# A change to a kernel

A Trainium2 kernel in raw Bass. Each change is traced through the code before it is run; then its result is given, and at the end why.

## The inputs

From the reference program:

~~~python
D_MODEL = 1024
BATCH = 1
SEQ = 512
DEPTH = 1
D_CONV = D_MODEL
CONV_A_WIDTH = 31
D_RNN = 1536
N_RNN_HEADS = 16
RNN_HEAD_DIM = D_RNN // N_RNN_HEADS
CONV_B_WIDTH = 4
LRU_C = 8.0
D_FF = 4 * D_MODEL
EPS = 1e-6
SPLITS = (D_CONV, D_CONV, D_RNN, D_RNN, D_MODEL, D_MODEL)
D_IN = sum(SPLITS)
DEPTH_2 = 2
N_A_LAYERS = DEPTH_2 // 2
N_B_LAYERS = DEPTH_2 - N_A_LAYERS
HGRN_EXPAND = 128
HGRN_HEADS = D_MODEL // HGRN_EXPAND
HGRN_DK = HGRN_EXPAND
HGRN_DV = D_MODEL // HGRN_HEADS
HGRN_CHUNK = 64
MLA_HEADS = 16
MLA_NOPE = 128
MLA_ROPE = 64
MLA_V = 128
MLA_Q_LORA = 256
MLA_KV_LORA = 256
ROPE_THETA = 10000.0
QBLOCK = 128
D_FF_2 = 4 * D_MODEL
_drawn_inputs = setup_inputs
def setup_inputs(seed=0):
    out = dict(first_inputs(seed))
    for name, value in second_inputs(seed + 1).items():
        if name != "x":
            out[name + "_2"] = value
    return out
def setup_inputs(seed=0):
    import zlib
    import numpy as np
    out = dict(_drawn_inputs(seed))
    spreads = {}
    factors = {'g_mix': 4.281,
     'conv_a_b': 2.858,
     'ln_g': 5.279,
     'ln_b': 6.024,
     'b_rg_a': 8.0,
     'b_rg_x': 8.0,
     'g_mlp': 2.754,
     'hgrn_norm_2': 3.411,
     'hgrn_g_norm_2': 4.615,
     'mla_norm_2': 8.0,
     'mla_q_norm_2': 8.0,
     'kv_in_norm_2': 8.0,
     'kv_norm_2': 8.0,
     'final_norm_2': 8.806,
     'mlp_norm_2': 3.877}
    for name, (base, spread) in spreads.items():
        noise = np.random.default_rng([zlib.crc32(name.encode()), seed]).standard_normal(out[name].shape)
        drawn = base * np.exp(spread * noise) if base else spread * noise
        out[name] = __import__('jax').numpy.asarray(drawn.astype(out[name].dtype))
    for name, factor in factors.items():
        out[name] = (out[name] * factor).astype(out[name].dtype)
    return out
~~~

## The kernel

This version passes the check below. Parts that the changes do not touch are left out, as marked.

~~~python
from contextlib import ExitStack
import numpy as np
import concourse.bass as bass
from concourse import mybir
P = 128
T = 512
TB = T // P
D = 1024
KD = D // P
HALF = T // 2
D_RNN = 1536
RT = D_RNN // P
# ... lines 13 to 21 left out
LEVELS = (64, 32, 16, 8, 4, 2, 1)
# ... lines 23 to 56 left out
    _at += 6 if _kind == "band" else 2
Z_TILES = _at
FIRST = {}
_at = 0
for _name, _n in CHUNKS:
# ... lines 62 to 68 stand in the diff
SEVEN = {}
UP = {}
for _n in MLPS:
    for _v in range(32):
        if _v % 8 < 4:
# ... lines 74 to 83 left out
def build_program(nc, a, out):
    ctx = ExitStack()
    with ctx:
        top = [nc.sbuf_base + (-nc.sbuf_base) % 32]
        def place(name, shape, dt, at=None):
            size = int(np.prod(shape[1:])) * (1 if dt == U8 else 4)
# ... lines 90 to 92 left out
            return nc.alloc_sbuf_tensor_at(name, list(shape), dt, offset=where), where
# ... lines 94 to 100 left out
        ident, _ = place("ident", [P, P], F32)
# ... lines 102 to 124 left out
        M, _ = place("M", [P, KD, T], F32, S + 40 * TILE + XBR_MORE)
        PAD = TAPS_A - 1
        UPAD, _ = place("UP", [P, 2, PAD + T], F32, a_tmp)
        VH, _ = place("VH", [P, 3, T], F32R, S + 32 * TILE + XBR_MORE)
        VL, _ = place("VL", [P, 3, T], F32R, S + 35 * TILE + XBR_MORE)
        BC, _ = place("BC", [P, T], F32R, a_rst)
        BL, _ = place("BL", [P, T], F32R, a_rst + TILE)
# ... lines 132 to 151 left out
        tiles_of = [
            ("HR", [P, T], F32),
            ("HZ", [P, T], F32), ("HQ", [P, T], F32), ("HK", [P, T], F32), ("HF", [P, T], F32),
            ("HGATE", [P, 2, T], F32),
            ("HVF", [P, T], F32), ("HV", [P, 2, TB, P], F32),
# ... lines 157 to 170 stand in the diff
        KN, _ = place("KN", [P, 4, T], F32, base)
        QN, _ = place("QN", [P, 4, T], F32, base + 4 * TILE)
        VT, _ = place("VT", [P, TB, 512], F32, base + 8 * TILE)
        TRIANGLE = TB * (TB + 1) // 2 * P
        PM, _ = place("PM", [P, 2, TRIANGLE], F32, base + 12 * TILE)
# ... lines 176 to 199 left out
        ps = ctx.enter_context(nc.psum_tensor("ps", [P, 8, T], F32))
# ... lines 201 to 211 left out
        def s_(name):
            if name not in S_:
                S_[name] = sem(name)
            return S_[name]
# ... lines 216 to 220 left out
            "qr_done": ("ml_done", KD), "qr_raw": ("ul_done", KD), "qr_mm": ("u_done", KD),
            "vt_done": ("x_fm", KD), "qn_mm": ("xc_sq", KD), "vt_mm": ("xc_add", KD - 1),
        }
        taken_after_mixer = {
            "sums_made": ("x_turned", 8), "sums_hi": ("xu_hi", 8), "sums_lo": ("xu_lo", 8), "x_gained": ("ma_done", 8),
# ... lines 226 to 231 stand in the diff
        def ff_sem(name):
            return ff(name)[0]
        def att(name, value):
            return s_(taken_over[name][0]), value + taken_over[name][1]
# ... lines 236 to 262 left out
        def dcol(name, k):
            return vec[:, bass.ds(k + COLUMN[name], 1)]
# ... lines 265 to 298 left out
        def norm_dve(dve, n, gain, between):
            for k in range(KD + 1):
# ... lines 301 to 307 left out
                if k >= 1:
                    dve.wait_ge(*at(n, "hi", k))
                    dve.tensor_tensor(XL[:, k - 1], tmp[:, 2 + (k - 1) % 2], XH[:, k - 1].bitcast(F32),
                                      ALU.subtract).then_inc(sig(n, "lo"), 1)
        def scaled_act(act, n, k, ready, gain, off=0, xh=XH):
            act.wait_ge(*ready)
            act.activation(xh[:, k], X[:, k], ACT.Copy, scale=col(gain, off + k)).then_inc(sig(n, "hi"), 1)
# ... lines 315 to 322 left out
        def scaled_dve(dve, n, k, gain, off=0, xh=XH, xl=XL):
            dve.wait_ge(*at(n, "hi", k + 1))
            dve.scalar_tensor_tensor(xl[:, k], X[:, k], col(gain, off + k), xh[:, k].bitcast(F32), ALU.mult,
                                     ALU.subtract).then_inc(sig(n, "lo"), 1)
# ... lines 327 to 339 left out
        def _(sp):
            sp.dma_start(ident[:], a["ident"]).then_inc(ident_in, 16)
# ... lines 342 to 542 left out
        def _(act):
# ... lines 544 to 581 left out
            ev = s_("z_evac")
# ... lines 583 to 688 left out
            def sum_act(st, chunks, n, gain, off=0, xh=XH, begun=0):
# ... lines 690 to 696 left out
                for k in range(KD):
                    act.activation(XG[k // 4][:, k % 4], X[:, k], ACT.Copy, scale=col(gain, off + k))\
                        .then_inc(ff_sem("x_gained"), 1)
# ... lines 700 to 707 left out
            def sums_hi(n, blocks):
                for j in blocks:
                    act.wait_ge(*ff("sums_made", 4 * MLPS.index(n) + j + 1))
                    act.activation(BLOCKS[n][0][:, j], SUM2[:, j % 2], ACT.Copy).then_inc(ff_sem("sums_hi"), 1)
# ... lines 712 to 718 left out
            def t_high(n, v, which):
                s = v % 2
                act.wait_ge(*ff("t_made", 3 * SEVEN[n, v] + 3))
                if which == 0:
                    act.activation(WTH[:, s, 0:2], ps[:, 4:6], ACT.Copy).then_inc(ff_sem("t_hi"), 1)
                elif which == 1:
                    act.activation(corner(w_hi, s), as_tiles(ps[:, 6]), ACT.Copy).then_inc(ff_sem("t_hi"), 1)
                else:
                    act.activation(WTH[:, s, 2], ps[:, 7], ACT.Copy).then_inc(ff_sem("t_hi"), 1)
            def keep_part(n, v, which):
                w, bank = SEVEN[n, v], 2 * (v % 2)
                act.wait_ge(*ff("part_done", 3 * w + which + 1))
                if which == 0:
                    act.wait_ge(*ff("u_y", y_before(n, v)))
                    act.wait_ge(*ff("sums_lo", 4 * MLPS.index(n) + 3))
                    act.activation(SN[:, 2], ps[:, bank, 0:HALF], ACT.Copy).then_inc(ff_sem("part_kept"), 1)
                elif which == 1:
                    act.activation(SN[:, 0:2].rearrange("p a t -> p (a t)"), ps[:, bank + 1], ACT.Copy)\
                        .then_inc(ff_sem("part_kept"), 1)
                else:
                    act.activation(SN[:, 3], ps[:, bank, 0:HALF], ACT.Copy).then_inc(ff_sem("part_kept"), 1)
            def f_high(n, v):
                u = UP[n, v]
                act.wait_ge(*ff("u_f", u + 1))
                act.activation(FH[:, 2 * (u % 4):2 * (u % 4) + 2], f_of(u), ACT.Copy).then_inc(ff_sem("u_fh"), 1)
            def mlp_act(n, after):
# ... lines 745 to 767 left out
                if n == "mlp0":
                    act.dma_start(HE[:, 0:2].rearrange("p l t -> p (l t)")[:, 0:MASK_COLUMNS], a["level_masks"])\
                        .then_inc(consts_in, 16)
                    act.dma_start(reset[:], a["reset"]).then_inc(consts_in, 16)
# ... lines 772 to 782 left out
            def after_mlp0(k):
                act.wait_ge(*at("mlp0", "dn", 28 + k + 1))
                act.activation(XH[:, k], X[:, k], ACT.Copy, scale=small[:, 48 + k:49 + k]).then_inc(sig("n_hg", "hi"), 1)
# ... lines 786 to 793 left out
            for n in range(2):
# ... lines 795 to 798 left out
                act.activation(FR[:] if n == 0 else rst[:, 1], rst[:, n], ACT.Exp, scale=-0.5).then_inc(s_("f_r"), 1)
            c = FIRST["hg"]
            split_hi(c + 2, 0)
            def gates_act(h, first=False, split=None):
                act.wait_ge(s_("h_f0"), h + 1)
                act.activation(HF[:], HF[:], ACT.Sigmoid).then_inc(s_("hf_sg"), 1)
                act.wait_ge(s_("hf_sg"), h + 1)
                act.activation(HF[:], HF[:], ACT.Identity, scale=small[:, bass.ds(h + 112, 1)],
                               bias=small[:, bass.ds(h + 88, 1)]).then_inc(s_("hf_f"), 1)
                if split is not None:
                    split()
                if not first:
                    act.wait_ge(s_("h_g"), 8 * h - 7)
                    act.wait_ge(s_("h_qk"), 14 * h)
                act.wait_ge(s_("hf_f"), h + 1)
                act.activation(HK[:], HF[:], ACT.Identity, scale=-1.0, bias=ones[:, 0:1]).then_inc(s_("hk_done"), 1)
                act.wait_ge(s_("h_q0"), h + 1)
                act.activation(HQ[:], HZ[:], ACT.Silu).then_inc(s_("hq_done"), 1)
            def out_gate_act(h, n):
                act.wait_ge(s_("h_g0"), h + 1)
                act.activation(HGATE[:, n], HGATE[:, n], ACT.Silu).then_inc(s_("hg_done"), 1)
            def decays_act(h, n, first=False):
                act.preload_act_table_set(LN_EXP)
                act.wait_ge(s_("hf_done"), h + 1)
                act.activation(HF[:], HF[:], ACT.Ln).then_inc(s_("h_ln"), 1)
                act.wait_ge(s_("h_scan"), h + 1)
                act.activation(HEB[:, n], HF[:], ACT.Exp).then_inc(s_("h_eb"), 1)
                act.wait_ge(s_("h_kd_arg"), h + 1)
                act.activation(HKD[:, n], HKD[:, n], ACT.Exp).then_inc(s_("h_kd_e"), 1)
# ... lines 828 to 835 stand in the diff
            def root_out(h):
                act.wait_ge(s_("h_mean"), h + 1)
                act.activation(rst[:, 0], ps[:, 7], ACT.Ln, bias=col("eps"), scale=1.0 / P).then_inc(s_("h_ms"), 1)
                act.wait_ge(s_("h_ms"), h + 2)
                act.activation(rst[:, 1], rst[:, 0], ACT.Exp, scale=-0.5).then_inc(s_("h_inv"), 1)
            def out_act(h):
                act.wait_ge(s_("h_t2"), h + 1)
                act.activation(OH[:, bass.ds(h, 1)], tmp[:, 1:2], ACT.Copy).then_inc(s_("oh_done"), 1)
            def head_act(h, n, more=True, first=False):
                if not first:
                    root_out(h - 1)
                if not first:
                    split_hi(2 * h + c + 3, 1)
                    out_act(h - 1)
                if more and not first:
                    split_hi(2 * h + c + 4, 0)
                act.wait_ge(s_("h_vt"), h + 1)
                act.activation(HV[:, n].rearrange("p b v -> p (b v)"), ps[:, 5], ACT.Copy).then_inc(s_("h_v"), 1)
                act.wait_ge(s_("h_kt"), h + 1)
                act.activation(HKT[:].rearrange("p b d -> p (b d)"), ps[:, 7, 0:384], ACT.Copy).then_inc(s_("h_kt_c"), 1)
                if more:
                    gates_act(h + 1, split=(lambda: split_hi(2 * h + c + 4, 0)) if first else None)
                out_gate_act(h, n)
                if more:
                    decays_act(h + 1, 1 - n)
# ... lines 861 to 866 stand in the diff
            decays_act(0, 0, first=True)
            head_act(0, 0, first=True)
            with act.Fori(0, HEADS_H // 2 - 1) as i:
                for n in range(2):
# ... lines 871 to 891 left out
            def small_rest(n, W, hi):
# ... lines 893 to 896 left out
                for k in range(2):
                    act.wait_ge(*at(n, "t", k + 1))
                    act.activation(hi[:, k], W[:, 2 + k], ACT.Copy).then_inc(sig(n, "hi"), 1)
# ... lines 900 to 908 left out
            def queries_act(i, heads):
                for h in heads:
# ... lines 911 to 914 left out
                    act.activation(QN[:, h], ps[:, h], ACT.Copy, scale=SCALE).then_inc(att("qn_done", 0)[0], 1)
            def rope_act(i, p):
                act.wait_ge(*att("qr_mm", 2 * i + p + 1))
                act.activation(QRAW[:, p], ps[:, 7], ACT.Copy, scale=SCALE).then_inc(att("qr_raw", 0)[0], 1)
            def values_out(i, blocks):
                for b in blocks:
# ... lines 921 to 924 left out
                    act.activation(VT[:, b], ps[:, 4 + b], ACT.Copy).then_inc(att("vt_done", 0)[0], 1)
            def head_group(i, more=True):
                for h in range(4):
                    act.wait_ge(halves, half_at(2 * i + c + 1, 0))
                    act.activation(KN[:, h], ps[:, h], ACT.Copy).then_inc(att("kn_done", 0)[0], 1)
# ... lines 930 to 938 left out
                def turned(h, blocks):
                    for b in blocks:
                        act.wait_ge(*att("a_pt", 16 * i + 4 * h + b + 9))
                        act.wait_ge(*att("a_pv", 4 * i + h + 1))
                        act.activation(PT[:, rows(b)], ps[:, 4 + b % 2, 0:(b + 1) * P], ACT.Copy).then_inc(att("a_ptc", 0)[0], 1)
                def out_hi(h):
                    act.wait_ge(*att("a_pv", 4 * i + h + 2))
                    act.activation(AH[:, bass.ds(4 * i + h, 1)], ps[:, 6:7], ACT.Copy).then_inc(att("ah_done", 0)[0], 1)
# ... lines 947 to 977 left out
            def rows_act(half):
                for b in range(TB):
                    act.wait_ge(s_("rows_turned"), TB * half + b + 1)
                    act.activation(y_half(b, half), ps[:, LAST_BANKS[1][b]], ACT.Copy).then_inc(s_("rows_kept"), 1)
# ... lines 982 to 1009 left out
        def _(dve):
# ... lines 1011 to 1074 left out
            ev = s_("z_evac")
# ... lines 1076 to 1122 left out
            def gate_input(i):
# ... lines 1124 to 1128 left out
                for j in range(3):
                    dve.wait_ge(s_("vh_done"), 3 * i + j + 1)
                    low = BL[:] if j == 1 else VL[:, j]
# ... lines 1132 to 1254 left out
            def sums(n, j):
                made = 4 * MLPS.index(n)
# ... lines 1257 to 1264 left out
                first, second, op = ((a21, a22, ALU.add), (SUM2[:, 0], a11, ALU.subtract), (a11, a21, ALU.subtract),
                                     (a12, SUM2[:, 1], ALU.subtract))[j]
                dve.tensor_tensor(SUM2[:, j % 2], first, second, op).then_inc(ff_sem("sums_made"), 1)
            def sums_low(n, j):
                dve.wait_ge(*ff("sums_hi", 4 * MLPS.index(n) + j + 1))
                dve.tensor_tensor(BLOCKS[n][1][:, j], SUM2[:, j % 2], BLOCKS[n][0][:, j].bitcast(F32), ALU.subtract)\
                    .then_inc(ff_sem("sums_lo"), 1)
            def t_make(n, v, which):
                s, c, w = v % 2, FIRST[n] + v, SEVEN[n, v]
                r = raw8(s)
                dve.wait_ge(*ff("t_lo", 3 * w - 2 + which))
                if which == 0:
# ... lines 1277 to 1281 left out
                    dve.tensor_tensor(ps[:, 4:6].rearrange("p j (k n) -> p j k n", n=P),
                                      r[:, :, P:2 * P].rearrange("p (j k) n -> p j k n", j=2),
                                      r[:, 0:4].rearrange("p k (j n) -> p j k n", j=2), ALU.subtract)\
                        .then_inc(ff_sem("t_made"), 1)
                elif which == 1:
                    dve.wait_ge(*ff("t_made", 3 * w + 1))
                    dve.tensor_tensor(as_tiles(ps[:, 6]), r[:, 4:8, P:2 * P], as_tiles(ps[:, 4]), ALU.subtract)\
                        .then_inc(ff_sem("t_made"), 1)
                else:
                    dve.wait_ge(*ff("t_made", 3 * w + 2))
                    dve.tensor_tensor(as_tiles(ps[:, 7]), r[:, 4:8, 0:P], as_tiles(ps[:, 6]), ALU.subtract)\
                        .then_inc(ff_sem("t_made"), 1)
            def t_low(n, v, which):
                s = v % 2
                dve.wait_ge(*ff("t_hi", 3 * SEVEN[n, v] + which + 1))
                if which == 0:
                    dve.tensor_tensor(WTL[:, s, 0:2], ps[:, 4:6], WTH[:, s, 0:2].bitcast(F32), ALU.subtract)\
                        .then_inc(ff_sem("t_lo"), 1)
                elif which == 1:
                    dve.tensor_tensor(corner(w_lo, s), as_tiles(ps[:, 6]), corner(w_hi, s).bitcast(F32), ALU.subtract)\
                        .then_inc(ff_sem("t_lo"), 1)
                else:
                    dve.tensor_tensor(WTL[:, s, 2], ps[:, 7], WTH[:, s, 2].bitcast(F32), ALU.subtract)\
                        .then_inc(ff_sem("t_lo"), 1)
            def y_and_f(n, v):
                u, bank = UP[n, v], 2 * (v % 2)
                dve.wait_ge(halves, half_at(FIRST[n] + v, 1))
                dve.wait_ge(*ff("u_f", u))
                if (n, v) in SEVEN:
                    dve.wait_ge(*ff("part_kept", 3 * SEVEN[n, v] + 3))
                    a_ = ps[:, bank:bank + 1, 0:HALF].to_broadcast([P, 2, HALF])
                    dve.tensor_tensor(tmp[:, 0:2, 0:HALF], ps[:, bank:bank + 2, HALF:T], SN[:, 2:4], ALU.add)\
                        .then_inc(ff_sem("u_y"), 1)
                    dve.tensor_tensor(tmp[:, 0:2, HALF:T], a_, SN[:, 0:2], ALU.add).then_inc(ff_sem("u_y"), 1)
                else:
                    dve.tensor_scalar(tmp[:, 0:2], ps[:, bank:bank + 2], 0.0, None, ALU.max).then_inc(ff_sem("u_y"), 2)
                dve.wait_ge(*ff("u_y", 2 * u + 2))
                dve.wait_ge(*ff("u_fl", u))
                if (n, v) in SEVEN:
                    dve.scalar_tensor_tensor(f_of(u), tmp[:, 0:2], 0.0, tmp[:, 0:2], ALU.max, ALU.mult)\
                        .then_inc(ff_sem("u_f"), 1)
                else:
                    dve.tensor_tensor(f_of(u), ps[:, bank:bank + 2], tmp[:, 0:2], ALU.mult).then_inc(ff_sem("u_f"), 1)
            def f_low(n, v):
                u = UP[n, v]
                dve.wait_ge(*ff("u_fh", u + 1))
                dve.tensor_tensor(FL[:, 6:8], f_of(u), FH[:, 6:8].bitcast(F32), ALU.subtract).then_inc(ff_sem("u_fl"), 1)
            scaled = [0]
            def down_scaled(dst, root):
                dve.tensor_tensor(dst, dst, root, ALU.mult).then_inc(ff_sem("d_scaled"), 1)
                scaled[0] += 1
                dve.wait_ge(*ff("d_scaled", scaled[0]))
            def mlp_dve(n, after):
                c = FIRST[n]
                root = rst[:, 0:1] if n == "mlp2" else rst[:, 1:2]
                def finish(v):
# ... lines 1338 to 1342 left out
                    if v == 4:
                        dve.wait_ge(*at("n_" + n, "inv", 1))
                        dve.tensor_tensor(root, rst[:, 1:2], rst[:, 1:2], ALU.mult).then_inc(ff_sem("root_2"), 1)
                        dve.wait_ge(*ff("root_2", MLPS.index(n) + 1))
# ... lines 1347 to 1387 left out
            dve.tensor_tensor(small[:, 80:88], col("hgrn_lb_logits_2", 0, 8), col("hgrn_lb_logits_2", 8, 8), ALU.subtract)\
                .then_inc(s_("f_gain"), 1)
            def after_mlp0(k):
                dve.wait_ge(*at("n_hg", "hi", k + 1))
                dve.scalar_tensor_tensor(XL[:, k], X[:, k], small[:, 48 + k:49 + k], XH[:, k].bitcast(F32), ALU.mult,
                                         ALU.subtract).then_inc(sig("n_hg", "lo"), 1)
                if k == 0:
                    return
                for n, acc in enumerate((HZ, HF)):
# ... lines 1397 to 1399 left out
                    dve.tensor_tensor(acc[:], acc[:] if k >= 2 else tmp[:, 2 * n], tmp[:, 2 * n + k % 2], ALU.add)\
                        .then_inc(s_("f_add"), 1)
            dve.wait_ge(s_("f_gain"), 1)
            mlp_dve("mlp0", after_mlp0)
# ... lines 1404 to 1414 stand in the diff
            fr = chain
            dve.wait_ge(s_("f_r"), 1)
            dve.wait_ge(s_("f_mm"), 2)
            fr.put(dve.tensor_tensor(rst[:, 1], ps[:, 6], FR[:], ALU.mult))
            fr.wait()
            dve.tensor_tensor(rst[:, 1], rst[:, 1], FR[:], ALU.mult).then_inc(s_("f_sums"), 1)
            dve.wait_ge(s_("f_r"), 2)
            fr.put(dve.tensor_tensor(HR[:], FR[:], rst[:, 1], ALU.mult))
# ... lines 1423 to 1425 left out
            def gates_dve(h):
                dve.wait_ge(halves, half_at(2 * h + c, 1))
                dve.tensor_tensor(HZ[:], ps[:, 0], HR[:], ALU.mult).then_inc(s_("h_q0"), 1)
                dve.tensor_tensor(HF[:], ps[:, 1], HR[:], ALU.mult).then_inc(s_("h_f0"), 1)
# ... lines 1430 to 1446 stand in the diff
                    st = ps[:, 7, b_ * P:(b_ + 1) * P]
                    if b_ == 0:
                        dve.tensor_copy(HS[:, 0], st).then_inc(s_("h_s"), 1)
                    else:
                        dve.wait_ge(s_("h_s"), 3 * h + b_)
                        dve.scalar_tensor_tensor(HS[:, b_], HS[:, b_ - 1], HEB[:, n, b_ * P + P - 1:b_ * P + P], st,
                                                 ALU.mult, ALU.add).then_inc(s_("h_s"), 1)
            def floor_dve(h):
                dve.wait_ge(s_("hk_done"), h + 1)
                dve.tensor_scalar(HF[:], HF[:], 2.0 ** -64, None, ALU.max).then_inc(s_("hf_done"), 1)
            def scan_dve(h):
                dve.wait_ge(s_("h_ln"), h + 1)
                dve.tensor_tensor_scan(HF[:], reset[:], HF[:], 0.0, ALU.mult, ALU.add).then_inc(s_("h_scan"), 1)
            def to_end_dve(h, n):
                dve.wait_ge(s_("h_scan"), h + 1)
                b4 = HF[:].rearrange("p (c t) -> p c t", t=P)
                last = b4[:, :, P - 1:P].to_broadcast([P, TB, P])
                dve.tensor_tensor(HKD[:, n].rearrange("p (c t) -> p c t", t=P), last, b4, ALU.subtract)\
                    .then_inc(s_("h_kd_arg"), 1)
            def decays_dve(h, levels):
                for l in levels:
                    m = LEVELS[l]
                    bv = HF[:].rearrange("p (g u t) -> p g u t", u=2, t=m)
                    ev = HE[:, l].rearrange("p (g u t) -> p g u t", u=2, t=m)
                    ref = bv[:, :, 0, m - 1:m].to_broadcast([P, T // (2 * m), m])
                    dve.tensor_tensor(ev[:, :, 0], ref, bv[:, :, 0], ALU.subtract).then_inc(s_("h_arg"), 1)
                    dve.tensor_tensor(ev[:, :, 1], bv[:, :, 1], ref, ALU.subtract).then_inc(s_("h_arg"), 1)
            def rest_dve(h, n):
                dve.wait_ge(halves, half_at(2 * h + c + 1, 1))
                dve.tensor_tensor(HVF[:], ps[:, 3], HR[:], ALU.mult).then_inc(s_("h_vf"), 1)
                dve.tensor_tensor(HGATE[:, n], ps[:, 2], HR[:], ALU.mult).then_inc(s_("h_g0"), 1)
            def keys_to_end_dve(h, n):
                dve.wait_ge(s_("h_kd_e"), h + 1)
                dve.tensor_tensor(HKD[:, n], HKD[:, n], HK[:], ALU.mult).then_inc(s_("h_kd"), 1)
            def decayed_dve(h, n, levels=range(len(LEVELS)), last=True):
                dve.wait_ge(s_("hq_done"), h + 1)
                for l in levels:
                    m = LEVELS[l]
                    ev = HE[:, l].rearrange("p (g u t) -> p g u t", u=2, t=m)
                    qv = HQ[:].rearrange("p (g u t) -> p g u t", u=2, t=m)
                    kv = HK[:].rearrange("p (g u t) -> p g u t", u=2, t=m)
                    dve.wait_ge(s_("h_e"), 7 * h + l + 1)
                    dve.tensor_tensor(ev[:, :, 0], ev[:, :, 0], kv[:, :, 0], ALU.mult).then_inc(s_("h_qk"), 1)
                    dve.tensor_tensor(ev[:, :, 1], ev[:, :, 1], qv[:, :, 1], ALU.mult).then_inc(s_("h_qk"), 1)
                if not last:
                    return
                dve.wait_ge(s_("h_eb"), h + 1)
                dve.tensor_tensor(HQD[:, n], HQ[:], HEB[:, n], ALU.mult).then_inc(s_("h_qd"), 1)
            def keep_dve(s):
                dve.wait_ge(lo_done, FIRST["hwo"] + s + 3)
                for half, w in enumerate((w_hi, w_lo)):
                    dve.tensor_copy(XH[:, 6 + s, half * 256:half * 256 + 256], w[:, s, 7 * 256:8 * 256])\
                        .then_inc(s_("h_kept"), 1)
            def head_dve(h, n, more=True, first=False):
                if more and not first:
                    gates_dve(h + 1)
                levels_dve(h, range(2 if first else 0, 4))
# ... lines 1504 to 1519 left out
                if more:
                    decays_dve(h + 1, range(3, len(LEVELS)))
# ... lines 1522 to 1529 left out
                dve.tensor_tensor(tmp[:, 1], tmp[:, 1], HGATE[:, n], ALU.mult).then_inc(s_("h_t2"), 1)
# ... lines 1531 to 1548 left out
            dve.tensor_tensor(HQD[:, 0], HQ[:], HEB[:, 0], ALU.mult).then_inc(s_("h_qd"), 1)
# ... lines 1550 to 1570 left out
            def small_norm_dve(n, W, gain, hi, lo):
# ... lines 1572 to 1575 left out
                for k in range(2):
                    dve.wait_ge(*at(n, "hi", k + 1))
                    dve.tensor_tensor(lo[:, k], W[:, 2 + k], hi[:, k].bitcast(F32), ALU.subtract).then_inc(sig(n, "lo"), 1)
# ... lines 1579 to 1600 left out
            def rope_dve(i, p):
# ... lines 1602 to 1611 left out
                dve.tensor_tensor(QLO[:, p], QRAW[:, p], QS[:, 2 * p].bitcast(F32), ALU.subtract).then_inc(qa, 1)
# ... lines 1613 to 1685 left out
        def _(pe):
# ... lines 1687 to 1778 left out
            def band_pe(c, i):
# ... lines 1780 to 1782 left out
                halves_of = {0: (VH[:, 0], VL[:, 0]), 4: (VH[:, 2], VL[:, 2])}
# ... lines 1784 to 1851 left out
            def single(c, kt, ev, xh, xl, banks=(0, 1, 2, 3), ready=None, begun=0):
                def four(i, first=0):
                    for j in range(first, 4):
                        chunk_in(4 * i + c + j)
                        pe.wait_ge(*ev(4 * i + j + 1))
# ... lines 1857 to 1867 left out
            def seven_products(n, v, xh, xl):
                s, w, bank = v % 2, SEVEN[n, v], 2 * (v % 2)
                lo, hi = slice(0, HALF), slice(HALF, T)
                high, low = [t[:, s].rearrange("p (k n) -> p k n", k=8) for t in (w_hi, w_lo)]
# ... lines 1872 to 1882 left out
                def sums_in(j):
                    pe.wait_ge(*ff("sums_lo", 4 * MLPS.index(n) + j))
# ... lines 1885 to 1891 left out
                part(one, *b(0, 0), *a_(0, lo), start=False).then_inc(ff_sem("part_done"), 1)
                pe.wait_ge(*ff("t_lo", 3 * w + 3))
                part(three, *t_(2), *a_(1, hi))
                sums_in(1)
                part(four, *t_(0), *s_block(0), start=False).then_inc(ff_sem("part_done"), 1)
                sums_in(2)
                pe.wait_ge(*ff("part_kept", 3 * w + 1))
                part(one, *b(0, 1), *s_block(1), start=False).then_inc(ff_sem("part_done"), 1)
                sums_in(4)
                pe.wait_ge(*ff("part_kept", 3 * w + 2))
                part(four, *b(1, 1), *s_block(3), start=False)
                pe.wait_ge(*ff("part_kept", 3 * w + 3))
                part(one, *t_(1), *s_block(2), start=False).then_inc(halves, 2)
            def mlp_pe(n, xh, xl):
                c = FIRST[n]
                for v in range(28 if n == "mlp2" else 32):
                    q, d, j = v // 8, v % 8, v % 2
                    chunk_in(c + v)
                    if d < 4:
                        if d < 2:
                            pe.wait_ge(*at(n, "dn", 8 * q + 2 * j + 2))
                        else:
                            pe.wait_ge(*ff("u_f", UP[n, v] - 1))
# ... lines 1915 to 1928 left out
                    else:
                        u = UP[n, 8 * q]
                        if d < 6:
                            pe.wait_ge(*ff("u_f", u + 3 + j))
# ... lines 1933 to 1948 left out
            def out_slices(n, bank, ks):
                chunk_in(c_o + n)
                last = ks[-1] == (6 if n < 2 else 7)
                if last and n < 2:
                    pe.wait_ge(s_("h_kept"), 2 * n + 2)
                h = [w8(w_hi, n % 2, j) for j in range(2)]
                l = [w8(w_lo, n % 2, j) for j in range(2)]
                for k in ks:
                    pe.wait_ge(s_("ho_done"), k + 1)
                    for j in range(2):
                        mm = product(ps[:, bank + j], [h[j][k]], [l[j][k]], [OH[:, k]], [OL[:, k]],
                                     start=k == 0, stop=k == KD - 1)
                        if last and k == ks[-1]:
                            mm.then_inc(halves, 1)
# ... lines 1963 to 1967 left out
            def turn_values(h):
                pe.wait_ge(s_("h_vf"), h + 1)
                for b in range(TB):
                    mm = pe.transpose(ps[:, 5, b * P:(b + 1) * P], HVF[:, b * P:(b + 1) * P], ident[:])
                mm.then_inc(s_("h_vt"), 1)
            def turn_keys(h, n):
                pe.wait_ge(s_("h_kd"), h + 1)
                pe.wait_ge(s_("h_ms"), h + 1)
                for b in range(3):
                    mm = pe.transpose(ps[:, 7, b * P:(b + 1) * P], HKD[:, n, b * P:(b + 1) * P], ident[:])
                mm.then_inc(s_("h_kt"), 1)
            def diagonal(h):
                pe.wait_ge(s_("h_t1"), h + 1)
                pe.wait_ge(s_("hq_done"), h + 1)
                for b in range(TB):
                    t = slice(b * P, (b + 1) * P)
                    mm = pe.matmul(ps[:, 6, t], HK[:, t], HQ[:, t], start=True, stop=True)
                mm.then_inc(s_("h_g"), 1)
            def level(h, l):
                m = LEVELS[l]
# ... lines 1988 to 2000 stand in the diff
                for b in range(3):
# ... lines 2002 to 2013 stand in the diff
            def mean_out(h):
                pe.wait_ge(s_("h_sq"), h + 1)
                pe.matmul(ps[:, 7], ones[:], tmp[:, 0], start=True, stop=True).then_inc(s_("h_mean"), 1)
            def head_pe(h, n, more=True, first=False):
# ... lines 2018 to 2021 left out
                else:
                    out_slices(0, 0, range(2))
                if not first:
# ... lines 2025 to 2027 left out
                else:
                    out_slices(0, 0, range(2, 6))
# ... lines 2030 to 2033 left out
                for l in range(len(LEVELS)):
# ... lines 2035 to 2037 left out
                    elif l < 3:
                        out_slices(1, 2, range(l, l + 1))
                    elif l == 3:
                        out_slices(0, 0, range(6, 7))
                    else:
# ... lines 2043 to 2056 stand in the diff
            pe.wait_ge(*at("mlp0", "dn", 34))
            gates_pe(0)
            pe.wait_ge(s_("f_add"), 2 * (KD - 1))
            pe.matmul(ps[:, 7], ones[:], HZ[:], start=True, stop=True).then_inc(s_("f_sums"), 1)
            pe.matmul(ps[:, 6], ones[:], HF[:], start=True, stop=True).then_inc(s_("f_mm"), 2)
            pe.wait_ge(*at("mlp0", "dn", 36))
            rest_pe(0)
            head_pe(0, 0, first=True)
# ... lines 2065 to 2068 left out
            out_slices(3, 6, range(KD))
# ... lines 2070 to 2234 left out
            def turn_rows(half):
                for b in range(TB):
                    if half:
                        pe.wait_ge(s_("rows_kept"), b + 1)
                    elif b == 0:
                        pe.wait_ge(*at("mlp2", "dn", 4 + 24))
                        pe.wait_ge(*ff("u_fl", UP["mlp2", 27] + 1))
                    for j in range(4):
                        mm = pe.transpose(ps[:, LAST_BANKS[1][b], j * P:(j + 1) * P], X[:, 4 * half + j, b * P:(b + 1) * P], ident[:])
                    mm.then_inc(s_("rows_turned"), 1)
            def last_down(half, part):
# ... lines 2246 to 2248 left out
                for b in range(TB):
                    if part == 0 and half:
                        pe.wait_ge(s_("rows_kept"), TB + b + 1)
                    elif part == 0 and b == 0:
                        pe.wait_ge(*ff("t_lo", 3 * SEVEN["mlp2", 27] + 3))
                        pe.wait_ge(*ff("u_f", UP["mlp2", 26] + 1))
                    dst, t = ps[:, LAST_BANKS[half][b]], slice(b * P, (b + 1) * P)
                    for j in range(4):
                        k = 4 * part + j
                        if half == 0 and b == 0:
                            pe.wait_ge(*ff("u_fl", UP["mlp2", 24 + k // 2] + 1))
# ... lines 2260 to 2267 left out
            last_down(0, 0)
            turn_rows(0)
            last_down(0, 1)
            turn_rows(1)
            last_down(1, 0)
# ... lines 2273 to 2279 stand in the diff
    inv_freq = np.float32(10000.0) ** (-np.arange(half, dtype=np.float32) / np.float32(half))
    ang = (np.arange(T, dtype=np.float32)[:, None] * inv_freq[None, :]).T
    cos, sin = np.cos(ang), np.sin(ang)
    swap = np.zeros((P, P), np.float32)
    swap[np.arange(P), np.arange(P) ^ half] = 1.0
    return np.concatenate([cos] * 4), np.concatenate([-sin, sin] * 2), swap
def constants():
    cos, sin, swap = rotary()
    r = np.ones((P, T), np.float32)
    r[:, ::P] = 0.0
    return {
        "ident": np.eye(P, dtype=np.float32), "ones": np.ones((P, P), np.float32),
        "level_masks": level_masks(), "reset": r, "cos": cos, "sin": sin, "swap": swap,
        "neg": np.triu(np.full((P, P), -1e30, np.float32), 1),
    }
def pack_bands(inputs):
    rows = [list(range(128)), 2 * list(range(128, 192)), 2 * list(range(192, 256)),
            2 * (list(range(96, 128)) + list(range(256, 288))), list(range(256, 384))]
    out = np.zeros((4, P, 2, 7, P), np.float32)
    for gate, name in enumerate(("w_rg_a", "w_rg_x")):
        w = np.asarray(inputs[name]).reshape(16, 96, 96)
        for i in range(4):
            full = np.zeros((3 * P, 3 * P), np.float32)
# ... lines 2303 to 2306 left out
    return np.ascontiguousarray(out.reshape(4, P, 14 * P))
def pack_vectors(inputs):
    cols = []
    for name, n in VECTOR_WIDTHS:
        if name == "eps":
            v = np.full((P, 1), EPS, np.float32)
        elif name in ("conv_a_w", "conv_b_w"):
            w = np.asarray(inputs[name])[0]
# ... lines 2315 to 2318 left out
    return np.ascontiguousarray(np.concatenate(cols, axis=1))
# ... lines 2320 to 2340 left out
~~~

## The check

Each version is built for the chip and then run in the instruction-level simulator with its race detector on. The run must end, and the outputs must be finite and agree with the reference within bounds. A version can fail by a data race, a semaphore race, a deadlock, NaN or inf, wrong values, a read of memory that it has not written, or a refusal by the build. The simulator fills memory that was never written with NaN and refuses most reads of bytes that still belong to an earlier tile.

## Change 1, to the kernel above

~~~diff
--- before.py
+++ after.py
@@ -62,7 +62,7 @@
     FIRST[_name] = _at
     _at += _n
 N_CHUNKS = _at
-MASK_COLUMNS = len(LEVELS) * 64 + P
+MASK_COLUMNS = len(LEVELS) * P + P
 MLPS = ("mlp0", "mlp1", "mlp2")
 def seven(n, v):
     return v % 8 < 4 and v >= 3
@@ -157,14 +157,14 @@
             ("HE", [P, 7, T], F32), ("HP", [P, T], F32), ("HQD", [P, 2, T], F32), ("HKD", [P, 2, T], F32),
             ("HEB", [P, 2, T], F32), ("reset", [P, T], F32),
             ("HKT", [P, 3, P], F32), ("HS", [P, 3, P], F32), ("masks", [P, 9 * 256], U8),
-            ("FR", [P, T], F32),
+            ("FR", [P, T], F32), ("HPT", [P, 2, P], F32),
         ]
         at_h, made = base + 16 * TILE, []
         for name, shape, dt in tiles_of:
             made.append(place(name, shape, dt, at_h)[0])
             size = int(np.prod(shape[1:])) * (1 if dt == U8 else 4)
             at_h += size + (-size) % 32
-        HR, HZ, HQ, HK, HF, HGATE, HVF, HV, HE, HP, HQD, HKD, HEB, reset, HKT, HS, masks, FR = made
+        HR, HZ, HQ, HK, HF, HGATE, HVF, HV, HE, HP, HQD, HKD, HEB, reset, HKT, HS, masks, FR, HPT = made
         AH, _ = place("AH", [P, HEADS_M, T], F32R, a_xh)
         AL, _ = place("AL", [P, HEADS_M, T], F32R, S)
         base = S + 16 * TILE
@@ -226,6 +226,7 @@
             "t_made": ("z_scaled", 8), "t_hi": ("vg_lo", 12), "t_lo": ("v_done", 12), "part_done": ("lru_m", 12),
             "part_kept": ("lru_done", 15), "u_y": ("mu_add", 7), "u_f": ("xc_done", 8), "u_fh": ("uh_done", 8),
             "u_fl": ("yb_evac", 8), "root_2": ("ch_done", 2), "d_scaled": ("v_part", 36),
+            "h_tb": ("lam_abs", 2), "h_pt": ("lam_e", 1),
         }
         def ff(name, value=0):
             return s_(taken_after_mixer[name][0]), value + taken_after_mixer[name][1]
@@ -828,8 +829,13 @@
                 if first:
                     split_hi(c + 3, 1)
                 for l in range(len(LEVELS)):
+                    if l == 3 and not first:
+                        turned_act(h - 1)
                     act.wait_ge(s_("h_arg"), 14 * h + 2 * l + 2)
                     act.activation(HE[:, l], HE[:, l], ACT.Exp).then_inc(s_("h_e"), 1)
+            def turned_act(h):
+                act.wait_ge(*ff("h_tb", h + 1))
+                act.activation(HPT[:].rearrange("p c t -> p (c t)"), ps[:, 5, 0:256], ACT.Copy).then_inc(ff_sem("h_pt"), 1)
             def square_out(h):
                 act.wait_ge(s_("h_o"), h + 1)
                 act.activation(tmp[:, 0], ps[:, 6], ACT.Square).then_inc(s_("h_sq"), 1)
@@ -861,6 +867,7 @@
                 else:
                     act.preload_act_table_set(LN_EXP)
                     split_hi(2 * h + c + 4, 0)
+                    turned_act(h)
                 square_out(h)
             act.sem_inc(s_("h_ms"), 1)
             gates_act(0, first=True)
@@ -1404,11 +1411,11 @@
             dve.memset(HP[:], 0.0).then_inc(s_("h_ready"), 1)
             dve.wait_ge(consts_in, 32 + 32)
             mk = HE[:, 0:2].rearrange("p l t -> p (l t)")
-            dve.tensor_copy(masks[:, 0:7 * 256].rearrange("p (l c t) -> p l c t", l=7, c=TB),
-                            mk[:, 0:7 * 64].rearrange("p (l c t) -> p l c t", l=7, c=1).to_broadcast([P, 7, TB, 64]))\
+            dve.tensor_copy(masks[:, 0:7 * 256].rearrange("p (l c t) -> p l c t", l=7, c=2),
+                            mk[:, 0:7 * P].rearrange("p (l c t) -> p l c t", l=7, c=1).to_broadcast([P, 7, 2, P]))\
                 .then_inc(s_("h_ready"), 1)
             dve.tensor_copy(masks[:, 7 * 256:9 * 256].rearrange("p (c t) -> p c t", c=TB),
-                            mk[:, 7 * 64:MASK_COLUMNS].rearrange("p (c t) -> p c t", c=1).to_broadcast([P, TB, P]))\
+                            mk[:, 7 * P:MASK_COLUMNS].rearrange("p (c t) -> p c t", c=1).to_broadcast([P, TB, P]))\
                 .then_inc(s_("h_ready"), 1)
             dve.wait_ge(s_("lb_done"), 1)
             dve.tensor_scalar(small[:, 112:120], small[:, 88:96], -1.0, 1.0, ALU.mult, ALU.add).then_inc(s_("h_ready"), 1)
@@ -1430,17 +1437,18 @@
             def levels_dve(h, levels):
                 for l in levels:
                     dve.wait_ge(s_("h_g"), 8 * h + l + 1)
-                    if l:
-                        dve.wait_ge(s_("h_g_free"), 8 * h + l)
                     dve.sem_inc(s_("h_g_seen"), 1)
                     if l == 0:
                         dve.copy_predicated(HP[:], masks[:, 7 * 256:9 * 256], ps[:, 6]).then_inc(s_("h_g_free"), 1)
                     else:
                         m = LEVELS[l - 1]
-                        dve.copy_predicated(
-                            HP[:].rearrange("p (g u t) -> p g u t", u=2, t=m)[:, :, 1],
-                            masks[:, (l - 1) * 256:l * 256].rearrange("p (g t) -> p g t", t=m),
-                            ps[:, 4 + (l - 1) % 2, 0:256].rearrange("p (g t) -> p g t", t=m)).then_inc(s_("h_g_free"), 1)
+                        halves_of = HP[:].rearrange("p (c b g u t) -> p b u c g t", c=2, b=2, u=2, t=m)
+                        chosen = masks[:, (l - 1) * 256:l * 256].rearrange("p (c b g t) -> p b c g t", c=2, b=2, t=m)
+                        made_ = ps[:, 4 + (l - 1) % 2, 0:256].rearrange("p (c b g t) -> p b c g t", c=2, b=2, t=m)
+                        for b in range(2):
+                            dve.wait_ge(s_("h_g_free"), 15 * h + max(2 * l - 2 + b, 1))
+                            dve.copy_predicated(halves_of[:, b, 1 - b], chosen[:, b], made_[:, b])\
+                                .then_inc(s_("h_g_free"), 1)
             def states_dve(h, n):
                 dve.wait_ge(s_("h_st"), h + 1)
                 for b_ in range(3):
@@ -1988,13 +1996,23 @@
                 if l == 1:
                     pe.wait_ge(s_("h_v"), h + 1)
                 if l >= 2:
-                    pe.wait_ge(s_("h_g_free"), 8 * h + l)
+                    pe.wait_ge(s_("h_g_free"), 15 * h + 2 * l - 1)
                 pe.wait_ge(s_("h_qk"), 14 * h + 2 * l + 2)
-                for b in range(TB):
-                    e = HE[:, l, b * P:(b + 1) * P]
-                    mm = pe.matmul(ps[:, 4 + l % 2, b * 64:b * 64 + 64].rearrange("p (g t) -> p g t", t=m), e,
-                                   e.rearrange("p (g u t) -> p g u t", u=2, t=m)[:, :, 1], start=True, stop=True)
+                for c in range(2):
+                    mm = pe.matmul(ps[:, 4 + l % 2, c * P:(c + 1) * P].rearrange("p (u g t) -> p u g t", u=2, t=m),
+                                   crossed(l, c, m, 0), crossed(l, c, m, 1), start=True, stop=True)
                 mm.then_inc(s_("h_g"), 1)
+            def crossed(l, c, m, moving):
+                e = HE[:, l, 2 * c * P:2 * (c + 1) * P]
+                groups, tokens = [2 * m, 64 // m], [1, m]
+                if moving:
+                    return bass.AP(e.tensor, e.offset + m, [e.ap[0], [P - m, 2], groups, tokens])
+                return bass.AP(e.tensor, e.offset, [e.ap[0], groups, [P + m, 2], tokens])
+            def turn_pairs(h):
+                pe.wait_ge(s_("h_g_free"), 15 * h + 15)
+                for c in range(2):
+                    mm = pe.transpose(ps[:, 5, c * P:(c + 1) * P], HP[:, (2 * c + 1) * P:(2 * c + 2) * P], ident[:])
+                mm.then_inc(ff_sem("h_tb"), 1)
             def states(h, n):
                 pe.wait_ge(s_("h_v"), h + 1)
                 pe.wait_ge(s_("h_kt_c"), h + 1)
@@ -2002,12 +2020,13 @@
                     mm = pe.matmul(ps[:, 7, b * P:(b + 1) * P], HKT[:, b], HV[:, n, b], start=True, stop=True)
                 mm.then_inc(s_("h_st"), 1)
             def outputs(h, n):
-                pe.wait_ge(s_("h_g_free"), 8 * h + 8)
                 pe.wait_ge(s_("h_s"), 3 * h + 3)
                 pe.wait_ge(s_("h_qd"), h + 1)
-                for b in range(TB):
+                for b in (0, 2, 1, 3):
+                    if b == 1:
+                        pe.wait_ge(*ff("h_pt", h + 1))
                     t = slice(b * P, (b + 1) * P)
-                    mm = pe.matmul(ps[:, 6, t], HV[:, n, b], HP[:, t], start=True, stop=b == 0)
+                    mm = pe.matmul(ps[:, 6, t], HV[:, n, b], HPT[:, b // 2] if b % 2 else HP[:, t], start=True, stop=b == 0)
                     if b:
                         mm = pe.matmul(ps[:, 6, t], HS[:, b - 1], HQD[:, n, t], start=False, stop=True)
                 mm.then_inc(s_("h_o"), 1)
@@ -2043,14 +2062,16 @@
                         out_slices(1, 2, range(l - 1, l))
                     if l == 2:
                         states(h, n)
+                turn_pairs(h)
                 if more:
                     rest_pe(h + 1, range(7, KD))
+                else:
+                    out_slices(1, 2, range(6, 7))
                 outputs(h, n)
                 if not more:
-                    out_slices(1, 2, range(6, 7))
-                    out_slices(2, 4, range(1))
+                    out_slices(2, 4, range(2))
                     mean_out(h)
-                    out_slices(2, 4, range(1, 7))
+                    out_slices(2, 4, range(2, 7))
                     for n_ in range(2):
                         out_closed(n_, 2 * n_)
                     out_slices(2, 4, range(7, KD))
@@ -2273,7 +2294,10 @@
             last_down(1, 1)
 def level_masks():
     s, t = np.arange(P)[:, None], np.arange(P)[None, :]
-    out = [((s // (2 * m) == t // (2 * m)) & (s % (2 * m) < m))[:, np.arange(P) % (2 * m) >= m] for m in LEVELS]
+    out = []
+    for m in LEVELS:
+        low, same = np.arange(P) % (2 * m) < m, s // (2 * m) == t // (2 * m)
+        out += [(same & low[:, None])[:, ~low], (same & ~low[:, None])[:, low]]
     return np.ascontiguousarray(np.concatenate(out + [s == t], axis=1).astype(np.float32))
 def rotary():
     half = ROPE // 2
~~~

### Trace

1. Hunks in order.
 - `MASK_COLUMNS` goes from 576 to 1024.
 - `HPT` [P, 2, P] F32 is appended after `FR`.
 - `h_tb` and `h_pt` ride on `lam_abs` (+2) and `lam_e` (+1).
 - ACT gains `turned_act`, which copies bank 5 to `HPT`. It is called inside `decays_act` at l == 3, and in the last head's else branch.
 - The mask copies are reshaped.
 - `levels_dve` makes two predicated copies per level, and `h_g_free` goes from 8 to 15 per head.
 - `level` runs two matmuls of 128 columns, through `crossed`.
 - `turn_pairs` transposes HP blocks 1 and 3 into bank 5.
 - `outputs` uses order 0, 2, 1, 3 and reads `HPT` for odd blocks.
 - The tail of `head_pe` reorders `out_slices`.
 - `level_masks` emits two 64-column parts per level.

2. Masks. The list has 14 parts of 64 plus 128, so 1024 columns. `HE[:, 0:2]` flattened is 2 * 512 = 1024, so the load fits exactly. The first copy reads columns 0:896 as 7 x 1 x 128, broadcast to 7 x 2 x 128 = 1792 = 7 * 256. The second reads 896:1024, broadcast four times to 512. The shapes agree. The DMA now fills all of `HE[:, 1]`, and whether other bytes live there in mlp0 depends on left-out lines.

3. Operands of `crossed`. With m = 64 and c = 0, the stationary columns are groups [128, 1], [192, 2], [1, 64]. They are tokens 0..63 (block 0, low, keys) and 192..255 (block 1, high, queries). The moving operand starts at 64 with [64, 2]: tokens 64..127 (block 0 queries), then 128..191 (block 1 keys).
 With m = 1 the stationary is [2, 64], [129, 2], [1, 1], that is 0, 129, 2, 131, and so on. The moving one starts at 1 with [127, 2], so 1, 3, .. and then 128, 130, ...
 The last token at c = 1 stays below 512. Each operand has at most three free dimensions, and partitions come from dim 0 alone, as the Trainium skill's SBUF page demands. The output is 128 fp32 columns at c * 128 in one bank. Legal on the printed rules.

4. Meaning of the products. Output partition s is low for a key of block 2c, high for a query of block 2c+1. Column u = 0 gives key times query at [s, t] for the even block. Column u = 1 gives query times key at [t, s], the odd block transposed.
 The mask parts are `(same & low[:, None])[:, ~low]`, then `(same & ~low[:, None])[:, low]`, which match u = 0 and 1. `halves_of[:, b, 1 - b]` picks high columns for b = 0 and low columns for b = 1. That agrees.
 Could unmasked cross-group products overflow? The exponents are `ref - bv` on the low half and `bv - ref` on the high, and the scanned logs of decays do not rise, so both are at most zero. The factors stay finite.

5. `copy_predicated` operands. For m = 32, HP is (c 2, b 2, g 2, u 2, t 32) = 512; the chosen mask and the PSUM view are (2, 2, 2, 32) = 256. After selection each is [P, 2, g, m], three free dimensions. One tensor comes from PSUM, one mask from SBUF, which respects the one-PSUM-input rule for VectorE.

6. `h_g_free` on DVE, head h. The diagonal makes 15h+1. Level 1: b = 0 waits 15h+1 and makes +2; b = 1 waits +1 and makes +3. Level 2: b = 0 waits +2, b = 1 waits +3. Level 7: waits +12 and +13, makes +14 and +15.
 Is the in-flight copy a hazard? When level 2, b = 0 starts, level 1, b = 1 may be unfinished. The first writes even blocks of HP, the second odd ones, so no bytes are shared. The same-b predecessor is always covered by the count.

7. `h_g_free` on PE. `level(h, l)` for l >= 2 waits 15h + 2l - 1. Bank 4 + l % 2 last held level l-2, copied by DVE step l-1, complete at 1 + 2(l-1) = 2l - 1. At l = 2 that is 3, at l = 6 it is 11. Exact. `turn_pairs` waits 15h + 15, so banks 4 and 5 are both drained before bank 5 is rewritten.

8. Bank 5 and HPT. Writers and readers run `turn_pairs` -> `h_tb` -> `turned_act` -> `h_pt` -> `outputs` at b == 1. Between, PE writes banks 2 and 3 (rest or slice 1) and bank 6, so no bank conflict with ACT.
 Can the next `turn_values` overwrite bank 5 too early? For the next head it would follow `outputs(h)` on PE, which already waited for `h_pt`; its call is in left-out lines. On the last head `out_slices(2, 4, ..)` writes banks 4 and 5, after the same wait.
 HPT's rewrite by head h+1 waits for a transpose issued after `outputs(h)`, and the Trainium skill's TensorE page has matmuls complete in program order. Closed.

9. HP reuse. The next diagonal copy waits `h_g` at 8(h+1)+1, from `diagonal(h+1)`, behind `outputs(h)` and `turn_pairs(h)` on PE. Unwritten HP elements stay zero from the memset: the lower side of even blocks, the upper side of odd blocks, the same positions for every head.

10. Outputs. Transposing HP blocks 1 and 3 gives [s, t] in `HPT[:, 0]` and `HPT[:, 1]`, and `b // 2` selects 0 and 1. Each group in bank 6 opens with start and closes at its second matmul before the next opens. The next start clears bits, not data, so no partial sum is lost. The final instruction is b = 3's state product, carrying `h_o`.

11. Deadlock at ACT. `decays_act(h+1)` blocks before l = 3 on `h_tb` of head h. That needs DVE's seven levels of head h, which need `h_qk` of head h, finished before. DVE would stall if it awaited `h_e` of head h+1 at level 3 or more, or `rest_dve(h+1)`, before finishing `levels_dve(h)`. The printed `decays_dve(h + 1, range(3, ..))` stands after the section that is left out; the exact order of the rest is not visible.
 Coverage of heads: 0..6 through `decays_act(h+1)`, the last through the else branch, `first` skipped. Eight `turned_act` for eight `turn_pairs`.

12. Tail. `out_slices(1, 2, range(6, 7))` now precedes `outputs` and waits `h_kept` 4. `keep_dve(1)` waits only `lo_done`, but its call site is left out. Slice 1's weights are already used at l = 0..2, so they can be there. `out_slices(2, 4, range(2))` adds only k = 1 ahead of `mean_out`; `OH[:, 1]` is long done.

13. Names and space. `HPT` adds 1024 bytes; the end of the region is left out. The offsets 2 and 1 of `lam_abs` and `lam_e` rest on unseen increments.

14. Weighing. All printed arithmetic, masks, counts and bank reuse agree, and no fault is found. The riskiest new access is the transpose into bank 5, closed by `pe.wait_ge(s_("h_g_free"), 15 * h + 15)` and `pe.wait_ge(*ff("h_pt", h + 1))`. What remains is placement of `HPT`, the taken semaphores' bases and the unseen DVE order. The forecast is a pass.

Verdict before the run: it passes the check (chance of passing: 74 in 100).

### Result

The version was refused by the build.

~~~text
AssertionError: matmul: the stationary operand (lhsT) lowers to [[3584, 128], [192, 2], [1, 64]], which must be a [K, M] pattern with exactly one free dimension (got 3 dims including the partition dim); slice or rearrange lhsT so its free dims merge (the compiler back end: "RHS AP can only have one free dimension")
  line 1693, in build_program: @block.tensor
  line 2085, in _: head_pe(0, 0, first=True)
  line 2054, in head_pe: level(h, l)
  line 2002, in level: mm = pe.matmul(ps[:, 4 + l % 2, c * P:(c + 1) * P].rearrange("p (u g t) -> p u g t", u=2, t=m),
~~~

## Trying a fix

The message says that `lhsT` of `pe.matmul` in `level(h, l)` lowers to `[[3584, 128], [192, 2], [1, 64]]` and must have exactly one free dimension. These are the numbers of `crossed(l, c, m, 0)` at m = 64: `groups` has count 1 and drops out, `[P + m, 2]` gives [192, 2], `tokens` gives [1, 64]. Step 3 called this operand legal; it is not. The set-off line is the second `return bass.AP` of `crossed`. Between m = 64 and 1 the gather has even more dimensions, so no slice merges them. A repair can put the 128 columns side by side in memory. Low halves of `HE` can stay; high halves of the two blocks of a pair change places when written. The view then needs three free dimensions per block parity, hence one more DVE instruction per level in `decays_dve` and in `decayed_dve`, each counted.

~~~diff
--- before.py
+++ after.py
@@ -811,5 +811,5 @@
                 if not first:
                     act.wait_ge(s_("h_g"), 8 * h - 7)
-                    act.wait_ge(s_("h_qk"), 14 * h)
+                    act.wait_ge(s_("h_qk"), 21 * h)
                 act.wait_ge(s_("hf_f"), h + 1)
                 act.activation(HK[:], HF[:], ACT.Identity, scale=-1.0, bias=ones[:, 0:1]).then_inc(s_("hk_done"), 1)
@@ -832,5 +832,5 @@
                     if l == 3 and not first:
                         turned_act(h - 1)
-                    act.wait_ge(s_("h_arg"), 14 * h + 2 * l + 2)
+                    act.wait_ge(s_("h_arg"), 21 * h + 3 * l + 3)
                     act.activation(HE[:, l], HE[:, l], ACT.Exp).then_inc(s_("h_e"), 1)
             def turned_act(h):
@@ -1435,4 +1435,6 @@
                 dve.tensor_tensor(HZ[:], ps[:, 0], HR[:], ALU.mult).then_inc(s_("h_q0"), 1)
                 dve.tensor_tensor(HF[:], ps[:, 1], HR[:], ALU.mult).then_inc(s_("h_f0"), 1)
+            def by_block(tile, m):
+                return tile.rearrange("p (c b g u t) -> p b u c g t", c=2, b=2, u=2, t=m)
             def levels_dve(h, levels):
                 for l in levels:
@@ -1445,8 +1447,8 @@
                         halves_of = HP[:].rearrange("p (c b g u t) -> p b u c g t", c=2, b=2, u=2, t=m)
                         chosen = masks[:, (l - 1) * 256:l * 256].rearrange("p (c b g t) -> p b c g t", c=2, b=2, t=m)
-                        made_ = ps[:, 4 + (l - 1) % 2, 0:256].rearrange("p (c b g t) -> p b c g t", c=2, b=2, t=m)
+                        made_ = ps[:, 4 + (l - 1) % 2, 0:256].rearrange("p (c g u t) -> p u c g t", c=2, u=2, t=m)
                         for b in range(2):
                             dve.wait_ge(s_("h_g_free"), 15 * h + max(2 * l - 2 + b, 1))
-                            dve.copy_predicated(halves_of[:, b, 1 - b], chosen[:, b], made_[:, b])\
+                            dve.copy_predicated(halves_of[:, b, 1 - b], chosen[:, b], made_[:, 1 - b])\
                                 .then_inc(s_("h_g_free"), 1)
             def states_dve(h, n):
@@ -1479,5 +1481,8 @@
                     ref = bv[:, :, 0, m - 1:m].to_broadcast([P, T // (2 * m), m])
                     dve.tensor_tensor(ev[:, :, 0], ref, bv[:, :, 0], ALU.subtract).then_inc(s_("h_arg"), 1)
-                    dve.tensor_tensor(ev[:, :, 1], bv[:, :, 1], ref, ALU.subtract).then_inc(s_("h_arg"), 1)
+                    to, of = by_block(HE[:, l], m), by_block(HF[:], m)
+                    for b in range(2):
+                        edge = of[:, b, 0][:, :, :, m - 1:m].to_broadcast([P, 2, 64 // m, m])
+                        dve.tensor_tensor(to[:, 1 - b, 1], of[:, b, 1], edge, ALU.subtract).then_inc(s_("h_arg"), 1)
             def rest_dve(h, n):
                 dve.wait_ge(halves, half_at(2 * h + c + 1, 1))
@@ -1492,9 +1497,11 @@
                     m = LEVELS[l]
                     ev = HE[:, l].rearrange("p (g u t) -> p g u t", u=2, t=m)
-                    qv = HQ[:].rearrange("p (g u t) -> p g u t", u=2, t=m)
+                    to, qv = by_block(HE[:, l], m), by_block(HQ[:], m)
                     kv = HK[:].rearrange("p (g u t) -> p g u t", u=2, t=m)
                     dve.wait_ge(s_("h_e"), 7 * h + l + 1)
                     dve.tensor_tensor(ev[:, :, 0], ev[:, :, 0], kv[:, :, 0], ALU.mult).then_inc(s_("h_qk"), 1)
-                    dve.tensor_tensor(ev[:, :, 1], ev[:, :, 1], qv[:, :, 1], ALU.mult).then_inc(s_("h_qk"), 1)
+                    for b in range(2):
+                        dve.tensor_tensor(to[:, 1 - b, 1], to[:, 1 - b, 1], qv[:, b, 1], ALU.mult)\
+                            .then_inc(s_("h_qk"), 1)
                 if not last:
                     return
@@ -1998,15 +2005,9 @@
                 if l >= 2:
                     pe.wait_ge(s_("h_g_free"), 15 * h + 2 * l - 1)
-                pe.wait_ge(s_("h_qk"), 14 * h + 2 * l + 2)
+                pe.wait_ge(s_("h_qk"), 21 * h + 3 * l + 3)
                 for c in range(2):
-                    mm = pe.matmul(ps[:, 4 + l % 2, c * P:(c + 1) * P].rearrange("p (u g t) -> p u g t", u=2, t=m),
-                                   crossed(l, c, m, 0), crossed(l, c, m, 1), start=True, stop=True)
+                    mm = pe.matmul(ps[:, 4 + l % 2, c * P:(c + 1) * P], HE[:, l, 2 * c * P:(2 * c + 1) * P],
+                                   HE[:, l, (2 * c + 1) * P:(2 * c + 2) * P], start=True, stop=True)
                 mm.then_inc(s_("h_g"), 1)
-            def crossed(l, c, m, moving):
-                e = HE[:, l, 2 * c * P:2 * (c + 1) * P]
-                groups, tokens = [2 * m, 64 // m], [1, m]
-                if moving:
-                    return bass.AP(e.tensor, e.offset + m, [e.ap[0], [P - m, 2], groups, tokens])
-                return bass.AP(e.tensor, e.offset, [e.ap[0], groups, [P + m, 2], tokens])
             def turn_pairs(h):
                 pe.wait_ge(s_("h_g_free"), 15 * h + 15)
~~~

Both matmul operands are now 128 adjacent columns of `HE`. Even blocks land in the high columns and odd blocks in the low ones, so `made_[:, 1 - b]` meets the unchanged masks. `h_arg` and `h_qk` now rise by 21 per head, and the three printed waits follow. A left-out wait on either would pass too early; that is the main new risk. Also untested are the bases under `h_tb` and `h_pt`, and the hidden DVE order. Chance of passing: 62 in 100.

The patched version passed the check.

The run confirms that two adjacent 128-column operands build and compute right values, and that the totals of 21 per head on `h_arg` and `h_qk` hold with the left-out lines; the patched version was not run on a chip. The patch cures the fault and keeps the two matmuls per level and the transposes. It adds DVE instructions: two more per level, 14 per head. No hunk was tested alone.

## Why change 1 failed

The deciding rule comes from the build's message: the stationary operand of a matmul may have one free dimension after merging. At the first level the outer step of 192 is not the inner step times the inner count, 1 * 64, so nothing merges. Before the change, `level` passed the contiguous 128-column block `e` as lhsT and kept the strided view on the moving side, which protected these lines.

On a chip. The build refuses this version, so no program exists and nothing reaches a chip.

The trace in hindsight. Step 3 went wrong. It wrote out the exact pattern, "groups [128, 1], [192, 2], [1, 64]", then closed with "at most three free dimensions" and "Legal on the printed rules". It assumed that a stationary operand may take as many free dimensions as any other. The checks it made (the partition rule, a count of three, the bounds and the one bank) do not include the rule that governs this case. Step 14 carried the error on: its list of what remains leaves the stationary operand out.

The code hinted otherwise: the replaced matmul put its strided view `e.rearrange("p (g u t) -> p g u t", u=2, t=m)[:, :, 1]` on the moving side and passed plain `e` as lhsT. That is a hint, not a statement of the rule.

The refused build tested none of the counts and waits of the later steps. The patched version keeps the mask tables of step 2, the `h_g_free` counts of steps 6 and 7 and the bank 5 handshake of step 8, and it passed with them. The layout of the products in step 4 changed: the columns of a bank now stand in token order. Step 10 is wrong on one small point: with `stop=b == 0`, block 0's group in bank 6 closes at its only matmul and not at a second one; its conclusion is not affected.

To carry over. When a change gives a matmul (outside DoubleRow) a hand-built or rearranged lhsT, reduce its free dimensions by dropping size-1 dims and merging those whose outer step equals the inner step times the inner count; more than one left is refused by this builder.
